# A change to a kernel

A Trainium2 kernel in raw Bass. Each change is traced through the code before it is run; then its result is given, and at the end why.

## The inputs

From the reference program:

~~~python
D_MODEL = 1024
BATCH = 1
SEQ = 512
DEPTH = 2
N_MIXERS = 3
EXPAND = 2
D_INNER = EXPAND * D_MODEL
GLA_HEADS = 4
GLA_DK = D_MODEL // GLA_HEADS
GLA_DV = D_INNER // GLA_HEADS
GLA_RANK = 16
GLA_GATE_NORM = 16.0
GLA_CHUNK = 64
DSA_HEADS = 16
DSA_HEAD_DIM = D_INNER // DSA_HEADS
IDX_HEADS = 8
IDX_DIM = 64
TOPK_MAX = 256
Q_BLOCK = 128
ATTN_SCALE = DSA_HEAD_DIM ** -0.5
INDEX_SCALE = (IDX_HEADS ** -0.5) * (IDX_DIM ** -0.5)
CONV_WIDTH = 31
ROPE_THETA = 500000.0
DSA_ROT_DIM = DSA_HEAD_DIM // 4
IDX_ROT_DIM = IDX_DIM // 4
PLE_DIM = 256
ALPHA = (2 * DEPTH) ** 0.25
BETA = (8 * DEPTH) ** -0.25
NORM_EPS = 1e-5
GLA_IN = 2 * GLA_HEADS * GLA_DK + 2 * D_INNER + GLA_RANK
DSA_IN = 2 * D_INNER + 2 * DSA_HEAD_DIM + IDX_HEADS * IDX_DIM + IDX_DIM + IDX_HEADS
CONV_IN = 3 * D_INNER
DEPTH_2 = 1
N_GROUPS = 5
HEAD_DIM = 64
GROUP_HEADS = 4
GROUP_W = GROUP_HEADS * HEAD_DIM
MIX_W = N_GROUPS * GROUP_W
N_MEM = 256
CHUNK = 128
CONV_K = 4
RWKV_DECAY_RANK = 16
EPS = 1e-6
def setup_inputs(seed=0):
    out = dict(first_inputs(seed))
    for name, value in second_inputs(seed + 1).items():
        if name != "x":
            out[name + "_2"] = value
    return out
def setup_inputs(seed=0):
    import zlib
    import numpy as np
    out = dict(_drawn_inputs(seed))
    spreads = {}
    factors = {'gla_b_a': 5.111,
     'gla_gn_g': 8.0,
     'sgu_norm_g_2': 24.543,
     'sgu_b_2': 11.357,
     'fox_q_g_2': 8.0,
     'fox_k_g_2': 8.0,
     'mlstm_conv_b_2': 24.234,
     'mlstm_i_b_2': 64.0,
     'mlstm_f_b_2': 39.76,
     'rwkv_w2_2': 7.352,
     'rwkv_a0_2': 6.832,
     'rwkv_k_k_2': 200.0,
     'rwkv_k_a_2': 3.127,
     'rwkv_ln_g_2': 9.198,
     'mem_norm_g_2': 8.0,
     'mem_q_g_2': 8.0,
     'mem_k_g_2': 8.0,
     'mlstm_out_g_2': 6.084}
    for name, (base, spread) in spreads.items():
        noise = np.random.default_rng([zlib.crc32(name.encode()), seed]).standard_normal(out[name].shape)
        drawn = base * np.exp(spread * noise) if base else spread * noise
        out[name] = jnp.asarray(drawn.astype(out[name].dtype))
    for name, factor in factors.items():
        out[name] = (out[name] * factor).astype(out[name].dtype)
    return out
~~~

## The kernel

This version passes the check below. Parts that the changes do not touch are left out, as marked.

~~~python
from contextlib import ExitStack
import numpy as np
import concourse.bass as bass
from concourse import mybir
from concourse.alu_op_type import AluOpType as ALU
F32 = mybir.dt.float32
F32R = mybir.dt.float32r
I32 = mybir.dt.int32
U32 = mybir.dt.uint32
ACT = mybir.ActivationFunctionType
AX = mybir.AxisListType.X
P = 128
T = 512
NT = T // P
D = 1024
KD = D // P
DI = 2048
KI = DI // P
COLS = 512
SEMAPHORES = 140
CHUNK = 256
RING = 2
# ... lines 23 to 26 left out
GLA_HEADS, GLA_DK, GLA_DV, GLA_RANK, GLA_CHUNK, GATE_NORM = 4, 256, 512, 16, 64, 16.0
NCH = T // GLA_CHUNK
# ... lines 29 to 32 left out
        self.past = {}
# ... lines 34 to 49 left out
    def add(self, name, n):
        self.count[name] += n
        return n
# ... lines 53 to 59 left out
class Program:
# ... lines 61 to 63 left out
        self.sem = Semaphores(nc, self.ctx)
    def sb(self, stack, name, shape, dtype=F32, side="left"):
        return stack.enter_context(self.nc.sbuf_tensor(name, shape, dtype, side=side))
# ... lines 67 to 70 left out
    def make_ring(self, sb):
        self.ring_at = self.address()
        self.w_high = sb("w_high", [P, RING, KD, CHUNK], F32R)
        self.w_low = sb("w_low", [P, RING, KD, CHUNK], F32R)
        self.w_ring = sb("w_ring", [P, RING, KD, CHUNK], F32)
        self.w_landed = [self.ctx.enter_context(self.nc.semaphore(f"w_landed{i}")) for i in range(RING)]
        self.w_high_made, self.w_low_made = (self.ctx.enter_context(self.nc.semaphore(n)) for n in ("w_high_made", "w_low_made"))
        self.landed_count = [0] * RING
        self.chunks = []
        self.splits = []
        self.chunk_used = []
        self.loaded = self.highs = self.lows = 0
        self.load_limit = 0
    def add_chunk(self, w, ranges, row=0, split=True, most=D):
# ... lines 85 to 98 stand in the diff
            for row in range(0, w.shape[0], most):
                self.add_chunk(w, [(c, min(c + CHUNK, b))], row, split, most)
        return first
    def release(self, name):
        self.chunk_used.append((self.sem[name], self.sem.count[name]))
# ... lines 104 to 110 stand in the diff
                    if split >= self.highs:
                        break
                    sp.wait_ge(self.w_low_made, split + 1)
                else:
                    if n - RING >= len(self.chunk_used):
# ... lines 116 to 123 stand in the diff
            i, n = self.highs, self.splits[self.highs]
            _, k, cols, _, landed = self.chunks[n]
            act.wait_ge(self.w_landed[n % RING], landed)
# ... lines 127 to 149 stand in the diff
        (lhs_high, lhs_low), (rhs_high, rhs_low) = lhs, rhs
        self.product(out, lhs_high, rhs_high, first, False)
        self.product(out, lhs_high, rhs_low, False, False)
        return self.product(out, lhs_low, rhs_high, False, last)
def to_feature_major_pe(g, pe, before, src, nk, nt, banks):
    nc, turned = g.nc, "turned"
    sem, past, add = g.sem, g.sem.past, g.sem.add
    done = ["turned_by_act", "turned_by_dve"]
# ... lines 158 to 166 left out
    sem, past, add = g.sem, g.sem.past, g.sem.add
# ... lines 168 to 172 left out
    sem, past, add = g.sem, g.sem.past, g.sem.add
    for k in range(1, nk, 2):
        dve.wait_ge(sem["turned"], past["turned"] + seen + k + 1)
        src = g.ps[:, banks[k % len(banks)], 0:n]
# ... lines 177 to 181 left out
def columns(parts, k, cols=slice(None)):
    return [part[:, k, cols] for part in parts]
def split_feature_major_pe(g, pe, before, src, nk, nt, banks, ks=None):
    sem, past, add = g.sem, g.sem.past, g.sem.add
# ... lines 186 to 192 left out
def split_feature_major_act(g, act, before, dst, nk, banks, scale=None, ks=None):
    sem, past, add = g.sem, g.sem.past, g.sem.add
# ... lines 195 to 198 left out
def split_feature_major_dve(g, dve, before, dst, nk, banks, scale=None, ks=None):
    sem, past, add = g.sem, g.sem.past, g.sem.add
# ... lines 201 to 206 left out
    nc, t, ps = g.nc, g.t, g.ps
    NFQ = HALF + IDX_HALF
    sem, past, count, add = g.sem, g.sem.past, g.sem.count, g.sem.add
# ... lines 210 to 222 left out
        both = g.sb(stack, "both", [P, 2, NT, NFQ])
# ... lines 224 to 333 left out
def phase_gla(g, mix_a, mix_b, gT, first):
    nc, t = g.nc, g.t
    sem, past, count, add = g.sem, g.sem.past, g.sem.count, g.sem.add
    NF = GLA_HEADS * GLA_DK // P
    DT = GLA_DK // P
    C = GLA_CHUNK
    AHEAD = NT - 1
    with ExitStack() as stack:
# ... lines 342 to 358 left out
        sq = qT[:, 0, :]
# ... lines 360 to 365 left out
        ps = g.ps
        HALVES = COLS // CHUNK
# ... lines 368 to 671 left out
    g.sem.end_phase(barrier=False)
def turn_token_tile_pe(g, pe, seen, src, j, banks):
    sem, past, add = g.sem, g.sem.past, g.sem.add
    for half, bank in enumerate(banks):
# ... lines 676 to 680 left out
    sem, past, add = g.sem, g.sem.past, g.sem.add
    for half, bank in enumerate(banks):
# ... lines 683 to 686 left out
    sem, past, add = g.sem, g.sem.past, g.sem.add
    for half, bank in enumerate(banks):
        dve.wait_ge(sem["turned_high"], past["turned_high"] + seen + half + 1)
        at = slice(half * KD // 2, (half + 1) * KD // 2), slice(j * P, (j + 1) * P)
        g.nc.vector.tensor_tensor(dst[1][:, at[0], at[1]], g.ps[:, bank, :].rearrange("p (k t) -> p k t", t=P), dst[0][:, at[0], at[1]].bitcast(F32),
                                  ALU.subtract).then_inc(sem["turned_low"], add("turned_low", 1))
def phase_post(g, layer, gT, first, then_norm, gT_at):
    nc, t = g.nc, g.t
    sem, past, count, add = g.sem, g.sem.past, g.sem.count, g.sem.add
    NH = D // COLS
    KP = 2
    HALVES = COLS // CHUNK
    LAST = NH * HALVES - 1
    ps = g.ps
# ... lines 701 to 876 left out
                dve.wait_ge(sem["x_back"], past["x_back"] + 16)
# ... lines 878 to 959 left out
                sp.dma_start(x[:], x_from).then_inc(sem["x_back"], add("x_back", 16))
# ... lines 961 to 968 left out
    g.sem.end_phase(barrier=False)
# ... lines 970 to 981 left out
def phase_dsa(g, qT, zT, gT, first):
    nc, t, ps = g.nc, g.t, g.ps
    sem, past, count, add = g.sem, g.sem.past, g.sem.count, g.sem.add
    IT = IDX_HEADS * IDX_DIM // P
    with ExitStack() as stack:
# ... lines 987 to 1017 left out
        if block:
# ... lines 1019 to 1050 left out
                def project(n, ks=range(KD)):
                    if n % PER == 0 and 0 in ks:
                        chunk[0] = g.chunk(pe, c_heads + n // PER)
                    w = chunk[0]
                    if 0 not in ks:
                        pass
                    elif n < 2:
                        pe.wait_ge(sem["kiT_ready" if n == 0 else "wi_copied"], past["kiT_ready" if n == 0 else "wi_copied"] + 1)
                    else:
                        b = n - 2
                        done = "q_copied" if b < DSA_HEADS else "z_gated"
                        pe.wait_ge(sem[done], past[done] + b % DSA_HEADS + 1)
                    for k in ks:
                        ins = g.split_product(ps[:, 6 + n % 2, :], columns(w, k, slice(n % PER * P, (n % PER + 1) * P)), columns(g.xT, k), k == 0, k == KD - 1)
                    if KD - 1 not in ks:
                        return
                    ins.then_inc(sem["head_ready"], add("head_ready", 1))
                    if n % PER == PER - 1:
                        g.release("head_ready")
# ... lines 1070 to 1124 left out
            def _(act):
# ... lines 1126 to 1146 left out
                def project(n):
                    h = n % DSA_HEADS
                    act.wait_ge(sem["head_ready"], past["head_ready"] + n + 1)
                    src = ps[:, 6 + n % 2, :]
                    if n < DSA_HEADS:
                        nc.scalar.activation(qT[:, h, :], src, ACT.Copy).then_inc(sem["q_copied"], add("q_copied", 1))
                    elif h < n_silu:
                        nc.scalar.activation(zT[:, h, :], src, ACT.Silu).then_inc(sem["z_gated"], add("z_gated", 1))
                    else:
                        nc.scalar.activation(zT[:, h, :], src, ACT.Tanh, scale=0.5).then_inc(sem["z_tanh"], add("z_tanh", 1))
                    if n % PER == PER - 1:
                        g.split_high(act, c_heads + n // PER + 1 + RING)
# ... lines 1159 to 1170 left out
                def exps(h):
                    for j in range(NT):
# ... lines 1173 to 1175 left out
                        row = prob[:, h % 2, j, 0:(j + 1) * P]
# ... lines 1177 to 1198 left out
            def _(dve):
# ... lines 1200 to 1227 left out
                def project(n):
                    h = n - DSA_HEADS
                    dve.wait_ge(sem["z_tanh"], past["z_tanh"] + h - n_silu + 1)
                    nc.vector.scalar_tensor_tensor(out=zT[:, h, :], in0=zT[:, h, :], scalar=1.0, in1=ps[:, 6 + n % 2, :],
                                                   op0=ALU.add, op1=ALU.mult).then_inc(sem["z_gated"], add("z_gated", 1))
# ... lines 1233 to 1273 left out
                def normalise(h):
# ... lines 1275 to 1279 left out
                    for j in range(NT):
# ... lines 1281 to 1283 left out
                        row = prob[:, h % 2, j, 0:(j + 1) * P]
# ... lines 1285 to 1311 left out
            def _(pool):
# ... lines 1313 to 1328 left out
                def project(n):
                    if n % PER == PER - 1:
                        g.split_low(pool, c_heads + n // PER + 1 + RING)
# ... lines 1332 to 1350 left out
    g.sem.end_phase(barrier=False)
GH, HD = 4, 64
GW = GH * HD
N_MEM = 256
MT = N_MEM // P
# ... lines 1356 to 1361 left out
D0 = C0 + 5 * GW + 2 * GH
M0 = D0 + 4 * GW + 2 * RANK2
# ... lines 1364 to 1369 stand in the diff
                           (D0 + GW, D0 + GW + RANK2), (D0 + 3 * GW + RANK2, D0 + 3 * GW + 2 * RANK2)],
                 "zA": [(A0 + 2 * GW, B0)], "zB": [(B0 + 3 * GW + GH, C0)],
# ... lines 1372 to 1375 left out
def phase_project(g, s, first):
    nc, t, ps = g.nc, g.t, g.ps
    sem, past, count, add = g.sem, g.sem.past, g.sem.count, g.sem.add
# ... lines 1379 to 1381 left out
    tiles = []
    def tok(c, col, width, engine, what):
        tiles.extend((w2[c], col, width, j, engine, what) for j in range(NT))
    def fm(c, col, n, engine, what, width=P):
# ... lines 1386 to 1408 left out
    with ExitStack() as stack:
        per = D // T
# ... lines 1411 to 1417 left out
        sq = [s.mixT[:, 4 * MT + half, :].rearrange("p (a d) -> p a d", d=GW) for half in range(2)]
        ss = s.head_ss
# ... lines 1420 to 1422 left out
        if block:
# ... lines 1424 to 1458 left out
            def _(act):
# ... lines 1460 to 1486 left out
                last = 0
                for i, (c, col, width, j, engine, what) in enumerate(tiles):
                    if c != last:
                        g.split_high(act, c_in + c + RING)
                        last = c
# ... lines 1492 to 1596 left out
def phase_heads(g, s):
    nc, t, ps = g.nc, g.t, g.ps
    sem, past, count, add = g.sem, g.sem.past, g.sem.count, g.sem.add
    with ExitStack() as stack:
        ksq = s.mixT[:, 0, :].rearrange("p (j d) -> p j d", j=MT)
        ss = g.sb(stack, "mem_ss", [P, MT * GH])
# ... lines 1603 to 1681 left out
    sem, add = g.sem, g.sem.add
# ... lines 1683 to 1687 left out
    sem, past, add = g.sem, g.sem.past, g.sem.add
    for i in range(2):
        dve.wait_ge(sem["y_turned"], past["y_turned"] + i + 1)
        g.nc.vector.tensor_tensor(s.mixT[:, mix_tile + i, :], g.ps[:, banks[i], :], s.zT[:, z_tile + i, :], ALU.mult).then_inc(sem["y_gated"], add("y_gated", 1))
def phase_fox(g, s):
    nc, t, ps = g.nc, g.t, g.ps
    sem, past, count, add = g.sem, g.sem.past, g.sem.count, g.sem.add
# ... lines 1695 to 1808 left out
def phase_mem(g, s):
    nc, t, ps = g.nc, g.t, g.ps
    sem, past, count, add = g.sem, g.sem.past, g.sem.count, g.sem.add
    PAIRS = GH // 2
# ... lines 1813 to 1942 left out
def phase_mlstm(g, s):
    nc, t, ps = g.nc, g.t, g.ps
    sem, past, count, add = g.sem, g.sem.past, g.sem.count, g.sem.add
    PAIRS = GH // 2
    with ExitStack() as stack:
# ... lines 1948 to 1953 left out
        y, sq = (g.room[:, 2, 2 * i:2 * i + 2, :].rearrange("p a (b d) -> p (a b) d", d=GW) for i in range(2))
        ss = g.sb(stack, "mlstm_ss", [P, NT * GH])
# ... lines 1956 to 2022 left out
                act.wait_ge(sem["before"], past["before"] + 1)
# ... lines 2024 to 2081 left out
                    nc.vector.tensor_tensor(s.decay[:], s.log_decay[:], s.decay[:], ALU.subtract).then_inc(sem["before"], add("before", 1))
# ... lines 2083 to 2132 left out
def phase_rwkv(g, s, w_out):
    nc, t, ps = g.nc, g.t, g.ps
    sem, past, count, add = g.sem, g.sem.past, g.sem.count, g.sem.add
    C = 64
    PAIRS = GH // 2
    LEVELS = 6
    with ExitStack() as stack:
        new = lambda name, shape: g.sb(stack, name, shape)
        shifted = s.shifted
        LT = new("LT", [P, NT, GH, P])
        RBT = new("RBT", [P, NT, GH, P])
        ar = new("ar", [P, PAIRS, NT, 2, P])
        bt = new("bt", [P, PAIRS, T])
        kt = new("kt", [P, PAIRS, T])
        end_decay = s.end_decay
        tok = new("rwkv_tok", [P, 4, NT, GW])
        bonus = new("bonus", [P, NT, GH])
        WT = new("WT", [P, PAIRS, T])
        U = new("U", [P, NT, GW])
# ... lines 2152 to 2170 stand in the diff
        with nc.Block("rwkv_prep", no_gpsimd_drain=True) as block:
            @block.vector
            def _(dve):
                tiles = lambda x: x.rearrange("p a (j t) -> p a j t", j=NT)
                for i in range(PAIRS):
                    nc.vector.tensor_tensor(ar[:, i, :, 0, :], tiles(s.kk[:])[:, i], tiles(s.decay[:])[:, i], ALU.mult).then_inc(sem["at"], add("at", 1))
                for i in range(PAIRS):
                    nc.vector.tensor_tensor(ar[:, i, :, 1, :], tiles(r_)[:, i], tiles(s.decay_at[:])[:, i], ALU.mult).then_inc(sem["rt"], add("rt", 1))
                dve.wait_ge(sem["at"], past["at"] + PAIRS)
                nc.vector.tensor_tensor(s.kk[:], s.kk[:], s.a_gate[:], ALU.mult).then_inc(sem["b_made"], add("b_made", 1))
                dve.wait_ge(sem["b_made"], past["b_made"] + 1)
                nc.vector.tensor_tensor(bt[:], s.kk[:], s.grow[:], ALU.mult).then_inc(sem["bt"], add("bt", 1))
                nc.vector.tensor_tensor(kt[:], k_, s.grow[:], ALU.mult).then_inc(sem["kt"], add("kt", 1))
                dve.wait_ge(sem["bt"], past["bt"] + 1)
# ... lines 2185 to 2198 left out
            def _(pe):
# ... lines 2200 to 2203 left out
                for n, which in enumerate(which for which in order for _ in range(NT // 2)):
# ... lines 2205 to 2209 left out
                    elif which == 3:
                        pe.wait_ge(sem["at"], past["at"] + PAIRS)
                    for j in (2 * j2, 2 * j2 + 1):
                        for i in range(PAIRS):
                            src = (hats[0][:, i, j * P:(j + 1) * P], hats[1][:, i, j * P:(j + 1) * P], v_[:, i, j * P:(j + 1) * P], ar[:, i, j, 0, :])[which]
                            at = (j - 2 * j2) * GW + i * P
                            ins = nc.tensor.transpose(ps[:, 4 + n % 4, at:at + P], src, g.ident[:])
                    ins.then_inc(sem["tok_turned"], add("tok_turned", 1))
            @block.sync
# ... lines 2219 to 2226 stand in the diff
            @block.tensor
            def _(pe):
                for j in range(NT):
                    tile = slice(j * P, (j + 1) * P)
                    for a, x in enumerate((bt, kt)):
# ... lines 2232 to 2259 left out
                    ins.then_inc(sem["X_ready"], add("X_ready", 1))
# ... lines 2261 to 2276 left out
                for j in range(NT):
# ... lines 2278 to 2281 left out
                    for h in range(GH):
                        rows = slice((h % 2) * HD, (h % 2 + 1) * HD)
                        at = (h // 2) * T + j * P
# ... lines 2285 to 2288 left out
                    ins.then_inc(sem["Mv_ready"], add("Mv_ready", 1))
                for j in range(NT):
                    pe.wait_ge(sem["Mv_copied"], past["Mv_copied"] + j + 1)
                    for h in range(GH):
                        ins = g.product(ps[:, 4 + j // 2, (j % 2) * GW + h * HD:(j % 2) * GW + (h + 1) * HD], TiT[:, j, h, :], sa[:, j, h * HD:(h + 1) * HD])
                    ins.then_inc(sem["U_ready"], add("U_ready", 1))
                pe.wait_ge(sem["WT_copied"], past["WT_copied"] + PAIRS)
                pe.wait_ge(sem["U_copied"], past["U_copied"] + NT)
                outputs = [(j, h) for j in range(NT) for h in range(GH)]
# ... lines 2298 to 2305 stand in the diff
                        out = slice(half * C, (half + 1) * C)
# ... lines 2307 to 2312 stand in the diff
                    if c:
                        pe.wait_ge(sem["state_new"], past["state_new"] + PAIRS * c)
                    for h in range(GH):
                        rows = slice((h % 2) * HD, (h % 2 + 1) * HD)
                        ins = g.product(ps[toks, h % 2, (h // 2) * HD:(h // 2 + 1) * HD], WT[rows, h // 2, c * C:(c + 1) * C], state[rows, c, h // 2, :])
                    ins.then_inc(sem["WS_ready"], add("WS_ready", 1))
# ... lines 2319 to 2358 stand in the diff
                        act.wait_ge(sem["X_ready"], past["X_ready"] + n + 1)
                        if m > 1:
                            act.wait_ge(sem["YT_ready"], past["YT_ready"] + n - NT + 1)
                        nc.scalar.activation(X[:, j], ps[:, n % 2, :].rearrange("p (h t) -> p h t", h=GH), ACT.Copy).then_inc(sem["X_copied"], add("X_copied", 1))
                act.wait_ge(sem["WT_ready"], past["WT_ready"] + NT)
                for i in range(PAIRS):
                    nc.scalar.activation(WT[:, i, :], ps[:, i, :], ACT.Copy).then_inc(sem["WT_copied"], add("WT_copied", 1))
                for j in range(NT):
                    act.wait_ge(sem["Mv_ready"], past["Mv_ready"] + j - j % 2 + 2)
                    nc.scalar.activation(sa[:, j, :], ps[:, 2 + j // 2, (j % 2) * GW:(j % 2 + 1) * GW], ACT.Copy).then_inc(sem["Mv_copied"], add("Mv_copied", 1))
# ... lines 2369 to 2391 stand in the diff
                    nc.gpsimd.tensor_tensor(s.mix_parts[1][:, tiles, :], s.mixT[:, tiles, :], s.mix_parts[0][:, tiles, :].bitcast(F32), ALU.subtract).then_inc(sem["mix_low"], add("mix_low", 1))
                pool.wait_ge(sem["U_ready"], past["U_ready"] + NT)
                g.split_low(pool)
            @block.vector
            def _(dve):
                for j in range(NT):
                    for a, dsts in enumerate(((LT, RBT), (MTt, RKT))):
                        for i in range(PAIRS):
# ... lines 2400 to 2402 left out
                            for w, (dst, mask) in enumerate(zip(dsts, (g.after64, g.not_before64))):
                                nc.vector.tensor_tensor(dst[:, j, 2 * i:2 * i + 2, :], both[:, :, w, :],
                                                                              mask[:].unsqueeze(1).to_broadcast([P, 2, P]), ALU.mult).then_inc(sem["pair_masked"], add("pair_masked", 1))
# ... lines 2406 to 2419 left out
                        dve.wait_ge(sem["X_ready"], past["X_ready"] + n - 1)
# ... lines 2421 to 2424 left out
                for n in range(total):
# ... lines 2426 to 2428 left out
                    if m < LEVELS - 1:
# ... lines 2430 to 2434 left out
                        nc.vector.tensor_tensor(Ti[:, j], Ti[:, j], ps[:, 2 + n % 2, :].rearrange("p (h t) -> p h t", h=GH), ALU.subtract).then_inc(sem["Ti_new"], add("Ti_new", 1))
                    dve.wait_ge(sem["YT_ready"], past["YT_ready"] + n + 1)
                    if n >= NT:
                        dve.wait_ge(sem["TiT_new"], past["TiT_new"] + n - NT + 1)
# ... lines 2439 to 2494 stand in the diff
                out_tiles = g.out[0].rearrange("(j p) d -> p j d", p=P)
                for n in range(D // COLS):
                    for j in range(NT):
                        sp.wait_ge(sem["out_added"], past["out_added"] + n * NT + j + 1)
                        sp.dma_start(out_tiles[:, j, n * COLS:(n + 1) * COLS], x_back[:, j, n * COLS:(n + 1) * COLS]).then_inc(sem["out_landed"], add("out_landed", 16))
                sp.wait_ge(sem["out_landed"], past["out_landed"] + 16 * NT * (D // COLS))
        g.sem.end_phase()
def second_block(g, first):
# ... lines 2503 to 2505 left out
    with ExitStack() as kept:
        new = lambda name, shape: g.sb(kept, name, shape)
        mix_at = g.address()
        s.mixT = new("mixT", [P, MIX_TILES, T])
# ... lines 2510 to 2513 left out
        with ExitStack() as raw:
# ... lines 2515 to 2517 left out
            with ExitStack() as mid:
                new = lambda name, shape: g.sb(mid, name, shape)
# ... lines 2520 to 2551 left out
def build(nc, t, out, upto=99, dump=None):
    g = Program(nc, t, out)
    with g.ctx:
# ... lines 2555 to 2559 left out
        g.ident, g.ones, g.not_before, g.after, g.same64, g.not_before64, g.after64 = (sb(name, [P, P]) for name in names)
        g.keep_state = sb("keep_state", [P, T])
        g.cols = sb("cols", [P, P])
# ... lines 2563 to 2570 left out
        g.ps = g.ctx.enter_context(nc.psum_tensor("ps", [P, 8, COLS], F32))
        g.vec_rows, at = [], {}
        row = 0
        def vec(name, view, width=P):
# ... lines 2575 to 2613 left out
        post_first.append(g.add_chunks(t["dsa_w_out"][0], 0, D))
        g.add_chunks(t["ple_gate_w"][1], 0, D)
        second_first = len(g.chunks)
        for name in SECOND_CHUNKS:
# ... lines 2618 to 2624 stand in the diff
        with ExitStack() as stack:
            mix_at = g.address()
            mix_a, mix_b = (g.sb(stack, f"mix_{n}", [P, KI, T]) for n in "ab")
            gT = [g.alias(f"gT_{part}", [P, KI, T], F32R, mix_at + 4 * KI * T * i) for i, part in enumerate(("high", "low"))]
# ... lines 2629 to 2660 left out
~~~

## The check

Each version is built for the chip and then run in the instruction-level simulator with its race detector on. The run must end, and the outputs must be finite and agree with the reference within bounds. A version can fail by a data race, a semaphore race, a deadlock, NaN or inf, wrong values, a read of memory that it has not written, or a refusal by the build. The simulator fills memory that was never written with NaN and refuses most reads of bytes that still belong to an earlier tile.

## Change 1, to the kernel above

~~~diff
--- before.py
+++ after.py
@@ -85,14 +85,26 @@
         rows = min(most, w.shape[0] - row)
         sources, at = [], 0
         for a, b in ranges:
-            sources.append((w[row:row + rows, a:b].rearrange("(k p) n -> p k n", p=P), at, b - a))
+            sources.append((w[row:row + rows, a:b].rearrange("(k p) n -> p k n", p=P), 0, rows // P, at, b - a))
             at += b - a
+        return self.add_sources(sources, rows // P, at, split)
+    def add_sources(self, sources, k, cols, split=True):
         n = len(self.chunks)
         self.landed_count[n % RING] += 16 * len(sources)
-        self.chunks.append((sources, rows // P, at, len(self.splits) if split else None, self.landed_count[n % RING]))
+        self.chunks.append((sources, k, cols, len(self.splits) if split else None, self.landed_count[n % RING]))
         if split:
             self.splits.append(n)
         return n
+    def add_rows(self, w, tiles, a, b):
+        sources, at = [], 0
+        for first, last in tiles:
+            sources.append((w[first * P:last * P, a:b].rearrange("(k p) n -> p k n", p=P), at, at + last - first, 0, b - a))
+            at += last - first
+        return self.add_sources(sources, at, b - a)
+    def slot(self, ring, i, k, cols):
+        if cols <= CHUNK:
+            return ring[:, i, 0:k, 0:cols]
+        return ring[:, i].rearrange("p (a b) n -> p a (b n)", b=cols // CHUNK)[:, 0:k, :]
     def add_chunks(self, w, a, b, split=True, most=D):
         first = len(self.chunks)
         for c in range(a, b, CHUNK):
@@ -104,7 +116,7 @@
     def load_chunks(self, sp, upto=None):
         upto = min(len(self.chunk_used) + 2 * RING, self.load_limit, len(self.chunks) if upto is None else upto)
         for n in range(self.loaded, upto):
-            sources, k, _, _, _ = self.chunks[n]
+            sources, k, width, _, _ = self.chunks[n]
             if n >= RING:
                 split = self.chunks[n - RING][3]
                 if split is not None:
@@ -116,8 +128,8 @@
                         break
                     used, products = self.chunk_used[n - RING]
                     sp.wait_ge(used, products)
-            for src, at, cols in sources:
-                sp.dma_start(self.w_ring[:, n % RING, 0:k, at:at + cols], src).then_inc(self.w_landed[n % RING], 16)
+            for src, k0, k1, at, cols in sources:
+                sp.dma_start(self.slot(self.w_ring, n % RING, k, width)[:, k0:k1, at:at + cols], src).then_inc(self.w_landed[n % RING], 16)
             self.loaded = n + 1
     def split_high(self, act, upto):
         while self.highs < len(self.splits) and self.splits[self.highs] < min(upto, self.load_limit):
@@ -127,23 +139,23 @@
             if i >= RING:
                 used, products = self.chunk_used[self.splits[i - RING]]
                 act.wait_ge(used, products)
-            self.nc.scalar.activation(self.w_high[:, i % RING, 0:k, 0:cols], self.w_ring[:, n % RING, 0:k, 0:cols], ACT.Copy).then_inc(self.w_high_made, 1)
+            self.nc.scalar.activation(self.slot(self.w_high, i % RING, k, cols), self.slot(self.w_ring, n % RING, k, cols), ACT.Copy).then_inc(self.w_high_made, 1)
             self.highs += 1
     def split_low(self, pool, upto=None):
         while self.lows < self.highs and (upto is None or self.splits[self.lows] < upto):
             i, n = self.lows, self.splits[self.lows]
             _, k, cols, _, _ = self.chunks[n]
             pool.wait_ge(self.w_high_made, i + 1)
-            self.nc.gpsimd.tensor_tensor(self.w_low[:, i % RING, 0:k, 0:cols], self.w_ring[:, n % RING, 0:k, 0:cols],
-                                         self.w_high[:, i % RING, 0:k, 0:cols].bitcast(F32), ALU.subtract).then_inc(self.w_low_made, 1)
+            self.nc.gpsimd.tensor_tensor(self.slot(self.w_low, i % RING, k, cols), self.slot(self.w_ring, n % RING, k, cols),
+                                         self.slot(self.w_high, i % RING, k, cols).bitcast(F32), ALU.subtract).then_inc(self.w_low_made, 1)
             self.lows += 1
     def chunk(self, pe, n):
         _, k, cols, split, landed = self.chunks[n]
         if split is None:
             pe.wait_ge(self.w_landed[n % RING], landed)
-            return self.w_ring[:, n % RING, 0:k, 0:cols]
+            return self.slot(self.w_ring, n % RING, k, cols)
         pe.wait_ge(self.w_low_made, split + 1)
-        return [w[:, split % RING, 0:k, 0:cols] for w in (self.w_high, self.w_low)]
+        return [self.slot(w, split % RING, k, cols) for w in (self.w_high, self.w_low)]
     def product(self, out, lhs, rhs, first=True, last=True, check=True):
         return self.nc.tensor.matmul(out, lhs, rhs, start=first, stop=last, skip_group_check=not check)
     def split_product(self, out, lhs, rhs, first, last):
@@ -1364,6 +1376,7 @@
 IN2 = M0 + 2 * GW
 GATES = 3 * GH
 MIX_TILES = 5 * GW // P
+OWN_TILES = (6, 7)
 SECOND_CHUNKS = {"uA": [(A0, A0 + GW)], "vA": [(A0 + GW, A0 + 2 * GW)],
                  "qB": [(B0, B0 + GW)], "kB": [(B0 + GW, B0 + 2 * GW)], "qM": [(M0, M0 + GW)], "vB": [(B0 + 2 * GW, B0 + 3 * GW)],
                  "small": [(B0 + 3 * GW, B0 + 3 * GW + GH), (C0 + 3 * GW + GH, C0 + 3 * GW + 2 * GH), (C0 + 3 * GW, C0 + 3 * GW + GH),
@@ -2152,19 +2165,26 @@
         sa = new("sa", [P, NT, GW])
         state = new("rwkv_state", [P, NCH + 1, PAIRS, C])
         MTt = new("MTt", [P, NT, GH, P])
+        RKT = new("RKT", [P, NT, GH, P])
         rooms = [g.room[:, i, h * NT:(h + 1) * NT].rearrange("p j (h t) -> p j h t", t=P) for i in range(2) for h in range(2)]
         first_slot = g.chunks[w_out][3] % RING
-        Ti, RKT = rooms[first_slot], rooms[1 - first_slot]
-        Cm, TiT = rooms[2 + first_slot][:, 0:2], rooms[3 - first_slot]
+        Ti, TiT = rooms[1 - first_slot], rooms[3 - first_slot]
+        Cm = bt[:].rearrange("p a (h t) -> p a h t", h=GH)
+        bonus_v = MTt[:].rearrange("p j h t -> p (j h t)")[:, 0:NT * GW].rearrange("p (j d) -> p j d", j=NT)
         ss = new("rwkv_ss", [P, NT * GH])
         flat = lambda x, i: x[:].rearrange("p j h t -> p (j h t)")[:, i * PAIRS * T:(i + 1) * PAIRS * T].rearrange("p (a t) -> p a t", a=PAIRS)
         hats = flat(MTt, 0), flat(MTt, 1)
         X = shifted[:, 0:4, :].rearrange("p a (h t) -> p a h t", h=GH)
         y = U
         x_back = shifted[:].rearrange("p (j a) t -> p j (a t)", j=NT)
-        HALF_TILES = MIX_TILES // 2
-        OWN = (6, 7)
+        OWN = OWN_TILES
         early = (slice(0, 3), slice(3, 6), slice(8, 10))
+        early_tiles = [k for k in range(MIX_TILES) if k not in OWN]
+        early_units = [(c, j) for c in range(D // CHUNK) for j in range(NT)]
+        early_bank = lambda u: 6 + u % 2
+        first_early = range(NCH)
+        own_units = [(n, j) for n in range(D // COLS) for j in range(NT)]
+        own_bank = lambda u: (0, 1, 2, 3, 6, 7, 4, 5)[u]
         r_, k_, v_, z_ = (shifted[:, PAIRS * i:PAIRS * (i + 1), :] for i in range(4))
         ch = lambda x: x.rearrange("p a (c i) -> p a c i", i=C)
         order = (2, 3, 0, 1)
@@ -2219,8 +2239,7 @@
             def _(sp):
                 g.load_chunks(sp)
         g.sem.end_phase()
-        y_in = lambda j: ps[:, 4 + 2 * (j // 2):6 + 2 * (j // 2), (j % 2) * P:(j % 2 + 1) * P].rearrange("p b (i d) -> p b i d", d=HD)
-        by_parity = lambda x: x.rearrange("p (i b d) -> p b i d", b=2, d=HD)
+        y_in = lambda j: ps[:, 4 + j // 2, (j % 2) * GW:(j % 2 + 1) * GW]
         g.load_limit = len(g.chunks)
         doubled = NT * (LEVELS - 1)
         with nc.Block("rwkv", no_gpsimd_drain=True) as block:
@@ -2298,8 +2317,8 @@
                 def output(j, h):
                     cols = slice(h * HD, (h + 1) * HD)
                     rows = slice((h % 2) * HD, (h % 2 + 1) * HD)
-                    bank = 4 + 2 * (j // 2) + h % 2
-                    at = slice(((j % 2) * PAIRS + h // 2) * HD, ((j % 2) * PAIRS + h // 2 + 1) * HD)
+                    bank = 4 + j // 2
+                    at = slice((j % 2) * GW + h * HD, (j % 2) * GW + (h + 1) * HD)
                     g.product(ps[:, bank, at], RKT[:, j, h, :], tok[:, 2, j, cols], True, False, check=False)
                     g.product(ps[:, bank, at], RBT[:, j, h, :], sa[:, j, cols], False, False, check=False)
                     for half in range(2):
@@ -2307,6 +2326,23 @@
                         ins = g.product(ps[out, bank, at], ar[rows, h // 2, j, 1, out], state[rows, 2 * j + half, h // 2, :], False, half == 1, check=False)
                     if h == GH - 1:
                         ins.then_inc(sem["y_ready"], add("y_ready", 1))
+                chunk = [None]
+                def early_out(u):
+                    c, j = early_units[u]
+                    if j == 0:
+                        chunk[0] = g.chunk(pe, w_out + c)
+                    if u == 0:
+                        pe.wait_ge(sem["mix_low"], past["mix_low"] + len(early))
+                    if u < 2:
+                        pe.wait_ge(sem["U_copied"], past["U_copied"] + NT)
+                    else:
+                        pe.wait_ge(sem["early_added"], past["early_added"] + u - 1)
+                    for i, k in enumerate(early_tiles):
+                        ins = g.split_product(ps[:, early_bank(u), 0:CHUNK], columns(s.mix_parts, k, slice(j * P, (j + 1) * P)), columns(chunk[0], i),
+                                              i == 0, i == len(early_tiles) - 1)
+                    ins.then_inc(sem["early_ready"], add("early_ready", 1))
+                    if j == NT - 1:
+                        g.release("early_ready")
                 for c in range(NCH):
                     j, b = c // 2, c % 2
                     toks = slice(b * C, (b + 1) * C)
@@ -2319,40 +2355,36 @@
                     place = [(slice(h * HD, (h + 1) * HD), ps[(h % 2) * HD:(h % 2 + 1) * HD, 2 + h // 2, 0:C]) for h in range(GH)]
                     for cols, out in place:
                         g.product(out, tok[toks, 1, j, cols], tok[toks, 2, j, cols], True, False, check=False)
-                    for n in range(2 * (c - 2), 2 * (c - 1)):
-                        if n >= 0:
-                            output(*outputs[n])
-                    pe.wait_ge(sem["sa_ready"], past["sa_ready"] + 2 * c + 2)
+                    early_out(first_early[c])
+                    pe.wait_ge(sem["sa_ready"], past["sa_ready"] + c + 1)
                     for cols, out in place:
                         ins = g.product(out, tok[toks, 0, j, cols], sa[toks, j, cols], False, True, check=False)
                     ins.then_inc(sem["S_ready"], add("S_ready", 1))
-                for n in range(2 * (NCH - 2), len(outputs)):
+                    for n in range(2 * (c - 1), 2 * c):
+                        if n >= 0:
+                            output(*outputs[n])
+                for n in range(2 * (NCH - 1), len(outputs)):
                     output(*outputs[n])
-                def project(n, c, tiles, done):
-                    w = g.chunk(pe, w_out + 2 * n + c)
-                    for j in range(NT):
-                        for k in tiles:
-                            ins = g.split_product(ps[:, n * CHUNK // COLS * NT + j, n % 2 * CHUNK:(n % 2 + 1) * CHUNK],
-                                                  columns(s.mix_parts, k, slice(j * P, (j + 1) * P)), columns(w, k - c * HALF_TILES), k == 0, done and k == tiles[-1] and c == 1)
-                        if done:
-                            ins.then_inc(sem["out_part"], add("out_part", 1))
-                    if done:
-                        g.release("out_part")
-                halves = [[k for k in range(MIX_TILES) if k // HALF_TILES == c] for c in range(2)]
-                pe.wait_ge(sem["state_new"], past["state_new"] + PAIRS * NCH)
-                pe.wait_ge(sem["mix_low"], past["mix_low"] + 2)
-                project(0, 0, halves[0], True)
-                pe.wait_ge(sem["mix_low"], past["mix_low"] + len(early))
-                project(0, 1, [k for k in halves[1] if k not in OWN], False)
+                for u in range(len(first_early), len(early_units)):
+                    early_out(u)
                 pe.wait_ge(sem["y_final"], past["y_final"] + NT)
                 to_gated(g, pe, y, [4, 5])
+                w = g.chunk(pe, w_out + D // CHUNK)
+                pe.wait_ge(sem["state_new"], past["state_new"] + PAIRS * NCH)
+                pe.wait_ge(sem["early_added"], past["early_added"] + len(early_units))
+                pe.wait_ge(sem["y_gated"], past["y_gated"] + len(OWN))
                 pe.wait_ge(sem["own_low"], past["own_low"] + len(OWN))
-                project(0, 1, OWN, True)
-                for n in range(1, D // CHUNK):
-                    for c in range(2):
-                        project(n, c, halves[c], True)
+                for u, (n, j) in enumerate(own_units):
+                    for i, k in enumerate(OWN):
+                        ins = g.split_product(ps[:, own_bank(u), :], columns(s.mix_parts, k, slice(j * P, (j + 1) * P)), columns(w, i, slice(n * COLS, (n + 1) * COLS)),
+                                              i == 0, i == len(OWN) - 1)
+                    ins.then_inc(sem["own_ready"], add("own_ready", 1))
+                g.release("own_ready")
             @block.scalar
             def _(act):
+                g.split_high(act, w_out + 1)
+                for tiles in early:
+                    nc.scalar.activation(s.mix_parts[0][:, tiles, :], s.mixT[:, tiles, :], ACT.Copy).then_inc(sem["mix_high"], add("mix_high", 1))
                 for m in range(1, LEVELS):
                     for j in range(NT):
                         n = NT * (m - 1) + j
@@ -2369,23 +2401,23 @@
                 for j in range(NT):
                     act.wait_ge(sem["U_ready"], past["U_ready"] + j - j % 2 + 2)
                     nc.scalar.activation(U[:, j, :], ps[:, 4 + j // 2, (j % 2) * GW:(j % 2 + 1) * GW], ACT.Copy).then_inc(sem["U_copied"], add("U_copied", 1))
-                g.split_high(act, w_out + 1)
-                for tiles in early:
-                    nc.scalar.activation(s.mix_parts[0][:, tiles, :], s.mixT[:, tiles, :], ACT.Copy).then_inc(sem["mix_high"], add("mix_high", 1))
-                for j in range(NT):
+                g.split_high(act, w_out + 3)
+                def y_squares(j):
                     act.wait_ge(sem["y_ready"], past["y_ready"] + j - j % 2 + 2)
-                    sq = RBT[:, j, 0:2, :].rearrange("p h t -> p (h t)").rearrange("p (i b d) -> p b i d", b=2, d=HD)
-                    nc.scalar.activation(sq, y_in(j), ACT.Square).then_inc(sem["y_sq"], add("y_sq", 1))
+                    nc.scalar.activation(RBT[:, j, 0:2, :].rearrange("p h t -> p (h t)"), y_in(j), ACT.Square).then_inc(sem["y_sq"], add("y_sq", 1))
+                y_squares(0)
+                y_squares(1)
+                g.split_high(act, w_out + 4)
+                y_squares(2)
+                y_squares(3)
                 act.wait_ge(sem["y_mean_sq"], past["y_mean_sq"] + 1)
                 nc.scalar.activation(ss[:], ss[:], ACT.Sqrt).then_inc(sem["y_root"], add("y_root", 1))
-                g.split_high(act, w_out + 2)
+                g.split_high(act, len(g.chunks))
                 for i, k in enumerate(OWN):
                     act.wait_ge(sem["y_gated"], past["y_gated"] + i + 1)
                     nc.scalar.activation(s.mix_parts[0][:, k, :], s.mixT[:, k, :], ACT.Copy).then_inc(sem["own_high"], add("own_high", 1))
-                g.split_high(act, len(g.chunks))
             @block.gpsimd
             def _(pool):
-                pool.wait_ge(sem["X_ready"], past["X_ready"] + doubled)
                 g.split_low(pool, w_out + 1)
                 for i, tiles in enumerate(early):
                     pool.wait_ge(sem["mix_high"], past["mix_high"] + i + 1)
@@ -2439,56 +2471,73 @@
                     else:
                         dve.wait_ge(sem["TiT_init"], past["TiT_init"] + NT)
                     nc.vector.tensor_tensor(TiT[:, j], TiT[:, j], ps[:, 4 + n % 2, :].rearrange("p (h t) -> p h t", h=GH), ALU.subtract).then_inc(sem["TiT_new"], add("TiT_new", 1))
+                heads = lambda x: x.rearrange("p (h d) -> p h d", d=HD)
+                dve.wait_ge(sem["Mv_ready"], past["Mv_ready"] + NT)
+                for j in range(NT):
+                    nc.vector.tensor_tensor(heads(bonus_v[:, j, :]), heads(tok[:, 2, j, :]), bonus[:, j, :].unsqueeze(2).to_broadcast([P, GH, HD]), ALU.mult).then_inc(sem["bonus_v"], add("bonus_v", 1))
+                dve.wait_ge(sem["x_back"], past["x_back"] + 16)
+                def early_added(u):
+                    c, j = early_units[u]
+                    cols = slice(c * CHUNK, (c + 1) * CHUNK)
+                    dve.wait_ge(sem["early_ready"], past["early_ready"] + u + 1)
+                    nc.vector.tensor_tensor(x_back[:, j, cols], x_back[:, j, cols], ps[:, early_bank(u), 0:CHUNK], ALU.add).then_inc(sem["early_added"], add("early_added", 1))
+                by_pair = lambda x, odd: x.rearrange("p (i b d) -> p b i d", b=2, d=HD)[:, odd]
                 for c in range(NCH):
                     j, b = c // 2, c % 2
                     toks = slice(b * C, (b + 1) * C)
                     dve.wait_ge(sem["WS_ready"], past["WS_ready"] + c + 1)
                     dve.wait_ge(sem["U_copied"], past["U_copied"] + NT)
                     for odd in range(2):
-                        nc.vector.scalar_tensor_tensor(out=by_parity(sa[toks, j, :])[:, odd], scalar=-1.0, in1=by_parity(U[toks, j, :])[:, odd],
-                                                                          in0=ps[toks, odd, 0:PAIRS * HD].rearrange("p (i d) -> p i d", d=HD),
-                                                                          op0=ALU.mult, op1=ALU.subtract).then_inc(sem["sa_ready"], add("sa_ready", 1))
+                        ins = nc.vector.scalar_tensor_tensor(out=by_pair(sa[toks, j, :], odd), scalar=-1.0, in1=by_pair(U[toks, j, :], odd),
+                                                             in0=ps[toks, odd, 0:PAIRS * HD].rearrange("p (i d) -> p i d", d=HD),
+                                                             op0=ALU.mult, op1=ALU.subtract)
+                    ins.then_inc(sem["sa_ready"], add("sa_ready", 1))
                     dve.wait_ge(sem["S_ready"], past["S_ready"] + c + 1)
                     if c:
                         dve.wait_ge(sem["state_new"], past["state_new"] + PAIRS * c)
                     for i in range(PAIRS):
                         nc.vector.scalar_tensor_tensor(out=state[:, c + 1, i, :], in0=state[:, c, i, :], scalar=end_decay[:, i, c:c + 1],
                                                                            in1=ps[:, 2 + i, 0:C], op0=ALU.mult, op1=ALU.add).then_inc(sem["state_new"], add("state_new", 1))
+                    early_added(first_early[c])
                 for j in range(NT):
                     dve.wait_ge(sem["y_sq"], past["y_sq"] + j + 1)
                     sq = RBT[:, j, 0:2, :].rearrange("p h t -> p (h t)")
                     nc.vector.tensor_reduce(ss[:, j * GH:(j + 1) * GH], sq.rearrange("p (h d) -> p h d", d=HD), AX, ALU.add).then_inc(sem["y_sums"], add("y_sums", 1))
+                    if j < 2:
+                        early_added(len(first_early) + j)
                 dve.wait_ge(sem["y_sums"], past["y_sums"] + NT)
                 nc.vector.tensor_scalar(ss[:], ss[:], 1.0 / HD, RMS_EPS, ALU.mult, ALU.add).then_inc(sem["y_mean_sq"], add("y_mean_sq", 1))
+                early_added(10)
                 dve.wait_ge(sem["y_root"], past["y_root"] + 1)
                 nc.vector.reciprocal(ss[:], ss[:]).then_inc(sem["y_rstd"], add("y_rstd", 1))
                 dve.wait_ge(sem["y_rstd"], past["y_rstd"] + 1)
-                heads = lambda x: x.rearrange("p (h d) -> p h d", d=HD)
-                n = 0
                 for j in range(NT):
-                    nc.vector.tensor_tensor(by_parity(y[:, j, :]), y_in(j),
-                                                              ss[:, j * GH:(j + 1) * GH].rearrange("p (i b) -> p b i", b=2).unsqueeze(3).to_broadcast([P, 2, PAIRS, HD]), ALU.mult).then_inc(sem["y_steps"], add("y_steps", 1))
-                    nc.vector.tensor_tensor(heads(sa[:, j, :]), heads(tok[:, 2, j, :]), bonus[:, j, :].unsqueeze(2).to_broadcast([P, GH, HD]), ALU.mult).then_inc(sem["y_steps"], add("y_steps", 1))
+                    nc.vector.tensor_tensor(heads(y[:, j, :]), heads(y_in(j)), ss[:, j * GH:(j + 1) * GH].unsqueeze(2).to_broadcast([P, GH, HD]), ALU.mult).then_inc(sem["y_steps"], add("y_steps", 1))
+                early_added(11)
                 for j in range(NT):
-                    dve.wait_ge(sem["y_steps"], past["y_steps"] + 2 * j + 2)
+                    dve.wait_ge(sem["y_steps"], past["y_steps"] + j + 1)
                     nc.vector.tensor_tensor(y[:, j, :], y[:, j, :], s.gains[:, 6, :], ALU.mult).then_inc(sem["y_gain"], add("y_gain", 1))
+                early_added(12)
+                dve.wait_ge(sem["bonus_v"], past["bonus_v"] + NT)
                 for j in range(NT):
                     dve.wait_ge(sem["y_gain"], past["y_gain"] + j + 1)
-                    nc.vector.tensor_tensor(y[:, j, :], y[:, j, :], sa[:, j, :], ALU.add).then_inc(sem["y_final"], add("y_final", 1))
+                    nc.vector.tensor_tensor(y[:, j, :], y[:, j, :], bonus_v[:, j, :], ALU.add).then_inc(sem["y_final"], add("y_final", 1))
+                for u in range(13, len(early_units)):
+                    early_added(u)
                 for i, k in enumerate(OWN):
                     dve.wait_ge(sem["y_turned"], past["y_turned"] + i + 1)
                     nc.vector.tensor_tensor(s.mixT[:, k, :], ps[:, 4 + i, :], s.zD[:, i, :], ALU.mult).then_inc(sem["y_gated"], add("y_gated", 1))
                 for i, k in enumerate(OWN):
                     dve.wait_ge(sem["own_high"], past["own_high"] + i + 1)
                     nc.vector.tensor_tensor(s.mix_parts[1][:, k, :], s.mixT[:, k, :], s.mix_parts[0][:, k, :].bitcast(F32), ALU.subtract).then_inc(sem["own_low"], add("own_low", 1))
-                dve.wait_ge(sem["x_back"], past["x_back"] + 16)
-                for n in range(D // COLS):
-                    for j in range(NT):
-                        cols = slice(n * COLS, (n + 1) * COLS)
-                        dve.wait_ge(sem["out_part"], past["out_part"] + 2 * NT * (COLS // CHUNK * (n + 1) - 1) + NT + j + 1)
-                        nc.vector.tensor_tensor(x_back[:, j, cols], x_back[:, j, cols], ps[:, n * NT + j, :], ALU.add).then_inc(sem["out_added"], add("out_added", 1))
+                dve.wait_ge(sem["early_added"], past["early_added"] + len(early_units))
+                for u, (n, j) in enumerate(own_units):
+                    cols = slice(n * COLS, (n + 1) * COLS)
+                    dve.wait_ge(sem["own_ready"], past["own_ready"] + u + 1)
+                    nc.vector.tensor_tensor(x_back[:, j, cols], x_back[:, j, cols], ps[:, own_bank(u), :], ALU.add).then_inc(sem["out_added"], add("out_added", 1))
             @block.sync
             def _(sp):
+                g.load_chunks(sp, w_out + RING + 1)
                 sp.wait_ge(sem["YT_ready"], past["YT_ready"] + doubled)
                 sp.dma_start(x_back, g.x_dram).then_inc(sem["x_back"], add("x_back", 16))
                 g.load_chunks(sp)
@@ -2618,7 +2667,9 @@
             g.add_chunk(t["w_in_2"][0], SECOND_CHUNKS[name])
         g.add_chunks(t["mem_w_kv_2"][0], 0, 2 * GW, split=False)
         g.load_limit = len(g.chunks)
-        g.add_chunks(t["w_out_2"][0], 0, D, most=MIX_TILES // 2 * P)
+        for a in range(0, D, CHUNK):
+            g.add_rows(t["w_out_2"][0], [(0, OWN_TILES[0]), (OWN_TILES[-1] + 1, MIX_TILES)], a, a + CHUNK)
+        g.add_rows(t["w_out_2"][0], [(OWN_TILES[0], OWN_TILES[-1] + 1)], 0, D)
         phase_load(g)
         g.main = ExitStack()
         g.block = g.main.enter_context(nc.Block("main", no_gpsimd_drain=True))
~~~

### Trace

1. Hunks in diff order.
   - `add_chunk` now gives five-field sources; `add_sources`, `add_rows` and `slot` are new.
   - `load_chunks`, `split_high`, `split_low` and `chunk` go through `slot`.
   - `OWN_TILES = (6, 7)`.
   - RWKV buffers: `RKT` gets its own buffer, `Ti` takes a new room, `Cm` aliases `bt`, `bonus_v` aliases `MTt`.
   - `y_in` and `output`: y moves from banks 4-7 to banks 4-5.
   - PE: `early_out` in banks 6/7, `own_units` over eight banks, outputs issued one chunk sooner.
   - Act: the first split and the `mix_high` copies move to the block start, with other splits spread out.
   - Pool: the `X_ready` wait is removed.
   - DVE: `bonus_v`, `early_added`, a single `sa_ready` increment per chunk, and own adds.
   - SP: an early `load_chunks(sp, w_out + RING + 1)`.
   - `build`: four chunks of 8 row tiles by 256 columns, then one of 2 by 1024.

2. Shapes. `add_rows` with [(0,6),(8,10)] gives slots 0:6 and 6:8, so k=8 and cols=256. `early_tiles` is [0..5,8,9], and `columns(chunk[0], i)` indexes in that same order. The last chunk has k=2 and cols=1024, so `slot` uses b=4: 8×256 becomes [P,2,1024]. It exactly fills the slot, and source `w[768:1024, 0:1024]` fits it. The own product reads 512 columns, one bank. Landed counts are 16 per source, so +32 for the early chunks and +16 for the last, matching the DMAs issued.

3. Does an early split overwrite live rooms? With `rooms` = high0, high1, low0, low1, `Ti` is now high of the other slot and `TiT` low of the other slot (`rooms[3 - first_slot]`). The split of `w_out` uses the first slot, which now holds neither `Cm` nor `Ti`. That accounts for the removed `X_ready` wait on Pool. The `w_out+1` split overwrites `Ti`; Act issues it after waiting `U_ready` +4, and PE issued the WT products before that. Pool's write of low over `TiT` follows `pool.wait_ge(sem["U_ready"], ... + NT)`. The room layout itself is left out; it is inferred from the sizes and the old slots.

4. `Cm` over `bt`: 2×512 elements become [P,2,4,128], the old shape. PE reads `bt` in the pair products for j=0..3. DVE's mask loop covers every j before its doubling code, and it consumes those products. The Cm writing lines are left out, so no fault can be read from them. `bonus_v` takes 1024 of `MTt`'s 2048 elements, written after `Mv_ready` + NT, beyond MTt's last visible reader.

5. `mix_parts` is now written from the block start. Its source tiles 0-5 and 8-9 are finished before this phase, and own tiles are excluded. Where `mix_parts` lives is left out. PE waits `mix_low` + 3 at unit 0.

6. PSUM. U sits in banks 4/5 and early units in 6/7. Units 0 and 1 wait `U_copied` + 4. Unit 2 (bank 6) waits `early_added` ≥ 1, so unit 0 was read; unit 15 (bank 7) waits ≥ 14, covering unit 13. WS stays in 0/1 and the state products in 2/3, so an accumulation started there survives the early unit in between. Own banks: 0-3 are covered by `state_new` + 16, 6/7 by `early_added` + 16, and 4/5 by `y_gated` + 2.

7. The y layout: does `start=True` in shared bank 4 destroy a neighbour? Each `output(j, h)` issues its four products consecutively, so the cleared bits belong only to finished heads. Another question is row tiles: h=0 ends with rows 0-63 and h=1 with rows 64-127, both in bank 4. The Trainium skill's PSUM page warns of concurrent writes from different row tiles of one tiling mode. Here the K=128 RKT and RBT products stand between them and occupy all rows, so the two half tiles are not adjacent. Act's read of bank 4 waits `y_ready` 2, after which PE's outputs write bank 5 only.

8. Outputs one chunk sooner. At c=1, n=0,1 is j=0, h=0,1: it needs sa chunks 0,1 and states 0,1. PE has waited `sa_ready` 2 and `state_new` 2. At c=3, n=4,5 is j=1: `sa_ready` 4 and `state_new` 6 cover chunks 2,3 and states 2,3. The tail n=14,15 follows c=7's wait.

9. `sa_ready` now increments only on the odd-parity DVE operation. Can the even half be late? The DVE queue is FIFO, so the second's completion covers the first for PE. No DVE instruction reads `sa` any longer.

10. Deadlock walk.
    - SP loads w_out, +1, +2; +2 needs low of w_out, made by Pool at the start from Act's first split.
    - At c=4 PE needs low of w_out+1: Act makes its high right after the U copies, and only then waits for unit 3 (`chunk_used` of w_out).
    - Act's `y_squares(0)` needs `y_ready` 2, reached after c=4.
    - Split w_out+3 waits unit 7, which c=7 supplies; its load waits low of w_out+1.
    - PE unit 10 needs 9 adds; DVE adds unit 8 after `y_sq` 1 and unit 9 after `y_sq` 2. Unit 11 needs 10 adds and unit 12 needs 11; unit 10's add comes before the `y_root` wait.
    - Act takes Sqrt, then waits unit 11 for the last chunk's slot; that unit depends on nothing later.
    - DVE adds 11 and 12, finishes y, then adds 13-15. Unit 15 needs 14 adds, available. No cycle appears.

11. Values. `y_steps` is now one increment per j and its wait is j+1. The bonus is read after `bonus_v` + 4. x_back's 16 early regions are each added once, after `x_back` + 16. The 8 own adds follow `early_added` + 16. `own_units` order n, j equals SP's `n * NT + j + 1`. The sum covers all ten tiles.

12. Resources. `RKT` adds 2048×4 = 8 KiB per partition; the phase total cannot be formed from the printed lines. Four semaphore names are added and `out_part` goes; how names are drawn from the 140 is left out. Operands are legal: GpSimd touches SBUF only, and each DVE operation has one PSUM input.

13. Weighing: no printed line shows a fault. The riskiest new access is the `w_out+1` split over `Ti`/`TiT`, closed by Act's `U_ready` waits and Pool's `U_ready` + NT. Left over are space for `RKT`, the unseen home of `mix_parts`, and the row-tile sharing of bank 4. The forecast is a pass.

Verdict before the run: it passes the check (chance of passing: 77 in 100).

### Result

The version failed with a data race.

~~~text
PsumBankConflict: PSUM bank conflict (core 0): PE WRITE(ps) and the earlier PE WRITE(ps) both use PSUM bank 4, partitions 0-31, and nothing orders them: the earlier instruction is PE instruction #8144 and engine PE is only synchronized with PE instructions through #8109. PSUM collision: two Tensor Engine matmuls from different row tiles (stationary operands at SBUF partitions 0 and 64, tiling mode 64x64) write the same PSUM bank quadrant (partitions 0-63 and 0-63) without ordering. The PE array runs different row tiles of one tiling mode concurrently; on trn2 this is NRT error 1004 (PSUM_COLLISION) at 4 or more fp32 columns per matmul and silently wrong sums at 1-2 columns.
Prior Instruction I-13918 :  PE Matmult out=[dt.float32@ps_set+2048:[[4096, 64], [1, 64]]] in=[dt.float32@rwkv_state_set:[[1152, 64], [1, 64]], dt.float32@ar_set+128:[[2048, 64], [1, 64]]] start_tensor_calc=False stop_tensor_calc=False tile_size=(64, 64) tile_position=(0, 0) 
Current Instruction I-13922 :  PE Matmult out=[dt.float32@ps_set+2112:[[4096, 64], [1, 64]]] in=[dt.float32@rwkv_state_set+73728:[[1152, 64], [1, 64]], dt.float32@ar_set+131200:[[2048, 64], [1, 64]]] start_tensor_calc=False stop_tensor_calc=False tile_size=(64, 64) tile_position=(64, 0) 
~~~

## Trying a fix

The message names two PE writes to PSUM bank 4, `ps` offsets 2048 and 2112: columns 0 and 64, half 0 of `output(0, 0)` and `output(0, 1)`. Their state operands start at partitions 0 and 64, hence tile positions (0, 0) and (64, 0). The earlier write is #8144; PE is synchronized only through #8109. The changed `bank = 4 + j // 2` puts both head parities in one bank. Step 7 relied on the full-row RKT and RBT products between them, which signal and wait for nothing. A repair can order the tiles or separate their banks. Even heads fit bank 4 and odd heads bank 5: 4 tiles × 2 heads × 64 = 512 columns, leaving 6/7 to the early units. The readers must follow, and `y_squares` must await all four tiles, since both banks stay written until then.

~~~diff
--- before.py
+++ after.py
@@ -2240,5 +2240,6 @@
                 g.load_chunks(sp)
         g.sem.end_phase()
-        y_in = lambda j: ps[:, 4 + j // 2, (j % 2) * GW:(j % 2 + 1) * GW]
+        y_in = lambda j: ps[:, 4:6, j * P:(j + 1) * P].rearrange("p b (i d) -> p b i d", d=HD)
+        by_parity = lambda x: x.rearrange("p (i b d) -> p b i d", b=2, d=HD)
         g.load_limit = len(g.chunks)
         doubled = NT * (LEVELS - 1)
@@ -2318,6 +2319,6 @@
                     cols = slice(h * HD, (h + 1) * HD)
                     rows = slice((h % 2) * HD, (h % 2 + 1) * HD)
-                    bank = 4 + j // 2
-                    at = slice((j % 2) * GW + h * HD, (j % 2) * GW + (h + 1) * HD)
+                    bank = 4 + h % 2
+                    at = slice((j * PAIRS + h // 2) * HD, (j * PAIRS + h // 2 + 1) * HD)
                     g.product(ps[:, bank, at], RKT[:, j, h, :], tok[:, 2, j, cols], True, False, check=False)
                     g.product(ps[:, bank, at], RBT[:, j, h, :], sa[:, j, cols], False, False, check=False)
@@ -2404,6 +2405,6 @@
                 g.split_high(act, w_out + 3)
                 def y_squares(j):
-                    act.wait_ge(sem["y_ready"], past["y_ready"] + j - j % 2 + 2)
-                    nc.scalar.activation(RBT[:, j, 0:2, :].rearrange("p h t -> p (h t)"), y_in(j), ACT.Square).then_inc(sem["y_sq"], add("y_sq", 1))
+                    act.wait_ge(sem["y_ready"], past["y_ready"] + NT)
+                    nc.scalar.activation(by_parity(RBT[:, j, 0:2, :].rearrange("p h t -> p (h t)")), y_in(j), ACT.Square).then_inc(sem["y_sq"], add("y_sq", 1))
                 y_squares(0)
                 y_squares(1)
@@ -2513,5 +2514,6 @@
                 dve.wait_ge(sem["y_rstd"], past["y_rstd"] + 1)
                 for j in range(NT):
-                    nc.vector.tensor_tensor(heads(y[:, j, :]), heads(y_in(j)), ss[:, j * GH:(j + 1) * GH].unsqueeze(2).to_broadcast([P, GH, HD]), ALU.mult).then_inc(sem["y_steps"], add("y_steps", 1))
+                    nc.vector.tensor_tensor(by_parity(y[:, j, :]), y_in(j),
+                                            ss[:, j * GH:(j + 1) * GH].rearrange("p (i b) -> p b i", b=2).unsqueeze(3).to_broadcast([P, 2, PAIRS, HD]), ALU.mult).then_inc(sem["y_steps"], add("y_steps", 1))
                 early_added(11)
                 for j in range(NT):
~~~

Each y bank now receives half-tile products from one row tile only, and the parity views restore head order for the squares and the scaling. The longer `y_ready` wait closes no cycle: all outputs precede unit 8, and the splits for `w_out+1` and `w_out+2` precede the squares. No buffer or semaphore is added. The risk left is a later fault that the first hid, in the early sums, chunk slots or aliases; the layout itself resembles the passing version's. Chance of passing: 80 in 100.

The patched version passed the check.

The pass confirms that separating even and odd heads over banks 4 and 5 clears the reported pair and that no second fault which the check finds was hidden behind it; the patched version was not run on a chip. It cures the fault by placement, with banks 6 and 7 still free for the early units. It gives up the change's head-ordered y layout and the overlap of the squares of tiles 0 and 1 with the later outputs.

## Why change 1 failed

The deciding rule is in the Trainium skill's PSUM page and in the message: matmuls from different row tiles of one tiling mode must not write one bank and quadrant at once, and software has to keep them apart. Before the change, `bank = 4 + 2 * (j // 2) + h % 2` did that by parity. Whether a chip collides here is unclear: the K=128 RKT and RBT products stand between the pair, and the simulator run does not test whether they separate it on a chip.

The trace in hindsight. Step 7 went wrong. It raised the right question and closed it with "they occupy all rows, so the two half tiles are not adjacent". The step named no rule by which a full-array matmul orders the row tiles on either side of it, and the page that the step cited leaves the synchronisation to software. The removed term `+ h % 2` in the bank index showed what had kept the tiles apart.

The patched version keeps the single `sa_ready` increment and passes the check, which settles nothing about a chip.

To carry over. When a change merges PSUM banks, list each matmul's stationary start partition per bank and quadrant, and look for a semaphore wait that covers the earlier matmul, or an explicit drain, between any two different row tiles of one tiling mode; full-array matmuls between them did not count as that order for this checker.
